# A change to a kernel

A Trainium2 kernel in raw Bass. Each change is traced through the code before it is run; then its result is given, and at the end why.

## The inputs

From the reference program:

~~~python
D_MODEL = 1024
BATCH = 1
SEQ = 2048
DEPTH = 1
CTX_LEN = 256
GRID_W = 64
EXPAND = 2
MIX_WIDTH = EXPAND * D_MODEL
HGRN_WIDTH = MIX_WIDTH // 2
FOURIER_WIDTH = MIX_WIDTH - HGRN_WIDTH
HGRN_HEAD_DIM = 128
HGRN_HEADS = HGRN_WIDTH // HGRN_HEAD_DIM
FOURIER_GROUPS = 4
FOURIER_GROUP_DIM = FOURIER_WIDTH // FOURIER_GROUPS
IN_WIDTH = 5 * HGRN_WIDTH + 2 * FOURIER_WIDTH
CHUNK = 32
POS_BASE = 10000.0
EPS = 1e-6
F_MIN = 1e-6
kernel_name = "hybrid_hgrn2_fnet_prefix"
F32 = jnp.float32
_drawn_inputs = setup_inputs
def setup_inputs(seed: int = 0) -> dict:
    key = jax.random.key(seed)
    ks = jax.random.split(key, 14)
    d = D_MODEL
    nrm = lambda k, s: jax.random.normal(k, s, dtype=F32)
    return {
        "x": nrm(ks[0], (BATCH, SEQ, d)),
        "c": nrm(ks[1], (BATCH, d)),
        "ctx": nrm(ks[2], (BATCH, CTX_LEN, d)),
        "c_ctx": nrm(ks[3], (d,)),
        "norm_w": 1.0 + 0.02 * nrm(ks[4], (DEPTH, d)),
        "w_ada": 0.5 * d ** -0.5 * nrm(ks[5], (DEPTH, d, 3 * d)),
        "b_ada": 0.01 * nrm(ks[6], (DEPTH, 3 * d)),
        "w_in": d ** -0.5 * nrm(ks[7], (DEPTH, d, IN_WIDTH)),
        "lower_bounds": 1.0 + 0.1 * nrm(ks[8], (2, DEPTH, HGRN_WIDTH)),
        "hgrn_norm_w": 1.0 + 0.02 * nrm(ks[9], (DEPTH, HGRN_WIDTH)),
        "w_fourier": FOURIER_GROUP_DIM ** -0.5 * nrm(ks[10], (DEPTH, FOURIER_GROUPS, FOURIER_GROUP_DIM, FOURIER_GROUP_DIM)),
        "b_fourier": 0.01 * nrm(ks[11], (DEPTH, FOURIER_WIDTH)),
        "w_out": MIX_WIDTH ** -0.5 * nrm(ks[12], (DEPTH, MIX_WIDTH, d)),
        "final_norm_w": 1.0 + 0.02 * nrm(ks[13], (d,)),
    }
def setup_inputs(seed=0):
    import zlib
    import numpy as np
    out = dict(_drawn_inputs(seed))
    spreads = {}
    factors = {'ctx': 51.148,
     'c_ctx': 64.0,
     'norm_w': 8.0,
     'b_ada': 8.0,
     'hgrn_norm_w': 27.864,
     'b_fourier': 51.017,
     'final_norm_w': 7.815}
    for name, (base, spread) in spreads.items():
        noise = np.random.default_rng([zlib.crc32(name.encode()), seed]).standard_normal(out[name].shape)
        drawn = base * np.exp(spread * noise) if base else spread * noise
        out[name] = __import__('jax').numpy.asarray(drawn.astype(out[name].dtype))
    for name, factor in factors.items():
        out[name] = (out[name] * factor).astype(out[name].dtype)
    return out
~~~

## The kernel

This version passes the check below. Parts that the changes do not touch are left out, as marked.

~~~python
from contextlib import ExitStack
from dataclasses import dataclass
import concourse.bass as bass
import numpy as np
from concourse import mybir
from concourse.alu_op_type import AluOpType as ALU
F32 = mybir.dt.float32
F32R = mybir.dt.float32r
U8 = mybir.dt.uint8
ACT = mybir.ActivationFunctionType
AX = mybir.AxisListType
P = 128
D = 1024
SEQ = 2048
CTX = 256
GRID_W = 64
KT = D // P
HEADS = 8
# ... lines 19 to 25 left out
NG = SEQ // GRP
# ... lines 27 to 31 left out
def mm3(nc, out, st_hi, st_lo, mv_hi, mv_lo, start, stop):
    nc.tensor.matmul(out, st_hi, mv_hi, start=start, stop=False)
    nc.tensor.matmul(out, st_hi, mv_lo, start=False, stop=False)
    return nc.tensor.matmul(out, st_lo, mv_hi, start=False, stop=stop)
def mm3_by_columns(nc, out, st_hi, st_lo, mv_hi, mv_lo, stop):
    n = out.shape[-1]
    for st, mv in ((st_hi, mv_hi), (st_hi, mv_lo), (st_lo, mv_hi)):
        for cols in (slice(0, n // 2), slice(n // 2, n)):
            last = nc.tensor.matmul(out[:, cols], st, mv[:, cols], start=False, stop=stop and st is st_lo and cols.stop == n)
    return last
# ... lines 42 to 46 left out
class Room:
# ... lines 48 to 53 left out
    def clear(self, pool, but=()):
# ... lines 55 to 60 left out
    def at(self, name, shape, offset, dt=F32):
        return self.nc.alloc_sbuf_tensor_at(f"{self.stage}_{name}", shape, dt, offset=offset)
    def slab(self, name, size):
        self.sb(name, [P, size], U8)
# ... lines 65 to 80 left out
W = 256
H_GROUP = KT * GRP * 4
N_BLOCKS = HG // W
KB = 1024
WORK = 78 * KB
HALF_LINE = 64
@dataclass
class Handover:
# ... lines 89 to 99 left out
    stored: list
# ... lines 101 to 107 left out
    all_stored: int
def front(nc, block, r, work, spare, bank, x_rows, ctx_rows, w_ada, w_in, conds, b_ada, b_ada_cols, norm_w_cols, bounds_cols, row_codes, col_code, masks_in,
          ident, masks, one_minus_lb, h_base, h_hi, h_lo, states, value_rows, tokens, waves_even, waves_odd, waves_mid, middle, middle_col, pair_stored, mid_here, pieces, gate_row):
    H = D // 2
    CT = CTX // P
    NB = N_BLOCKS
    HC = KT * CTX * 4
    VALUE_BLOCK = (0, 1, 5, 14)
    BLOCK_V3, BLOCK_F, BLOCK_Q = 6, 12, 13
    HOME = (0, 1, 0, 0, 0, 0, 1, 1, 1, 1, 1, 1, 0, 1, 0)
    def block_c(h):
        return 2 + h if h < 3 else 4 + h
    EVENS, ODDS = 3, 2
    EVEN_N, ODD_N = (HALF + 2) // EVENS, HALF // ODDS
    E_STEPS, STEPS = EVENS * KT, (EVENS + ODDS) * KT
    FILLS = [*((0, f) for f in range(KT + 1)), (1, KT), *((1, f) for f in range(KT)), (2, KT), (2, 0), (3, KT), *((2, f) for f in range(1, KT))]
    WAVE_FILL = len(FILLS)
    FIRST_FILL = WAVE_FILL + (EVENS + ODDS) * FG
    UNITS = 3 * NG
    LAST_FILL = FIRST_FILL + UNITS
    WAVE_STORE = 3 * KT
    FIRST_STORE = WAVE_STORE + (EVENS + ODDS) * FG
    LAST_STORE = FIRST_STORE + UNITS
    WAVE_BANKS = (0, 1, 2, 3, 5, 6, 7)
    def wave_bank(n_fill):
        return bank[WAVE_BANKS[(n_fill - WAVE_FILL) % len(WAVE_BANKS)]]
    def fill_of(n, f):
        return LAST_FILL + f if n == NB - 1 and f < KT else FILLS.index((n, f))
    def store_of(n, f):
        return LAST_STORE + f if n == NB - 1 else KT * n + f
# ... lines 138 to 144 stand in the diff
    lo = [r.at("lo0", [P, KT, W], work + 16384, F32R), r.at("lo1", [P, KT, W], work + 36864, F32R)]
    out = [r.at(f"out{i}", [P, 2, W], work + 24576 + 2048 * i) for i in range(2)]
    rows_sc = r.at("rows_sc", [P, GRP], work + 24576)
    stage0 = [r.at(f"stage{b}", [P, D], work + 28672 + 4096 * b) for b in range(4)]
    TMP = 3
    tmp = [r.at(f"tmp{i}", [P, GRP], work + 45056 + 2048 * i) for i in range(TMP)]
    col = r.at("col", [P, H], work + 51200)
    junk = r.at("junk", [P, D], work + 53248)
    v_ctx = r.at("v_ctx", [P, CT, HG], work + 45056)
    key = r.at("key", [P, 2, CTX], work + 53248)
    gate = r.at("gate", [P, 2, CTX], work + 55296)
    key_t = r.at("key_t", [P, 2, CT, P], work + 57344)
    state = r.at("state", [P, 2, P], work + 59392)
    little = work + 76 * KB
    w_raw = [r.at(f"w_raw{i}", [P, FG, 2 * P], at) for i, at in enumerate((spare, spare + 4 * KB, work + 60 * KB, work + 64 * KB))]
    w_fold, w_low = ([r.at(f"{n}{k}", [P, FG, P], work + (30 + 4 * k) * KB, dt) for k in range(KT)] for n, dt in (("w_fold", F32), ("w_low", F32R)))
    w_high = [r.at(f"w_high{k}", [P, FG, P], work + (28 + 4 * k) * KB, F32R) for k in range(KT)]
    w_odd = [r.at(f"w_odd{k}", [P, FG, P], work + 2 * k * KB) for k in range(KT)]
    w_mid = r.at("w_mid", [P, KT, 2 * FG], spare + 11712, F32R)
    even_at, odd_at = ([work + at * KB + HALF_LINE for at in places] for places in ((68, 72, 16, 20), (68, 72, 60, 64)))
    token_hi = [[r.at(f"token_hi{o}{i}", [P, GRP], at, F32R) for i, at in enumerate(places)] for o, places in enumerate((even_at, odd_at))]
    token_raw, token_lo = ([[r.at(f"{n}{o}{i}", [P, GRP], at + 2 * KB, dt) for i, at in enumerate(places)]
                            for o, places in enumerate((even_at, odd_at))] for n, dt in (("token_raw", F32), ("token_lo", F32R)))
    here = [r.at(f"here{i}", [P, GRP], spare + 2 * KB * i) for i in range(2)]
    both = [r.at(f"both{i}", [P, GRP], spare + (4 + 2 * i) * KB) for i in range(2)]
    there = r.at("there", [P, GRP + 1], spare + 8 * KB)
    mid_out = r.at("mid_out", [2 * FG, EVEN_N], spare + 10304)
    mid_rows = r.at("mid_rows", [FG, HALF + 2], spare)
# ... lines 173 to 180 left out
    stage_c = [r.at(f"stage_c{b}", [P, D], hc_base + HC + 4096 * b) for b in range(CT)]
    row0 = [r.at(f"row0{b}", [P, H], h_base + 2048 * b) for b in range(4)]
    row2 = [r.at(f"row2{b}", [P, H], hc_base + 2048 * b) for b in range(4)]
# ... lines 184 to 203 left out
    stored = [r.sem(f"stored{i}") for i in range(2)]
# ... lines 205 to 234 left out
    def slot(s):
# ... lines 236 to 273 left out
    def _(sp):
# ... lines 275 to 307 left out
        def load_tokens(s):
# ... lines 309 to 314 left out
            sp.dma_start(slot(s)[1][:, 0:n], tokens[odd][k * P:(k + 1) * P, at:at + n]).then_inc(token_here[s % 4], DMA)
# ... lines 316 to 374 left out
    def _(v):
# ... lines 376 to 384 left out
        def split_rows(g):
            for k in range(KT):
                e = g * KT + k
                v.wait_ge(modulated, e + 1)
                nc.vector.tensor_copy(h_hi[g][:, k, :], tmp[e % TMP][:]).then_inc(split_hi, 1)
                v.wait_ge(split_hi, e + 1)
                nc.vector.tensor_tensor(h_lo[g][:, k, :], tmp[e % TMP][:], h_hi[g][:, k, :].bitcast(F32),
# ... lines 392 to 401 left out
        def split_block(p, landed, size=W):
            b = HOME[p]
            v.wait_ge(w_here, landed * DMA)
            nc.vector.tensor_copy(hi[b][:, :, 0:size], raw[:, :, 0:size]).then_inc(hi_done, 1)
            v.wait_ge(hi_done, p + 1)
            nc.vector.tensor_tensor(lo[b][:, :, 0:size], raw[:, :, 0:size], hi[b][:, :, 0:size].bitcast(F32),
                                    ALU.subtract).then_inc(lo_done, 1)
        def weigh(h):
# ... lines 410 to 412 left out
            for d in range(2):
                last = nc.vector.tensor_scalar(key[:, d, :], key[:, d, :], one_minus_lb[:, d, h:h + 1], None, ALU.mult)
# ... lines 415 to 430 left out
        def pair_tokens(i):
# ... lines 432 to 434 left out
            nc.vector.tensor_tensor(here[b][:], h_hi[g][:, k, :].bitcast(F32), h_lo[g][:, k, :].bitcast(F32), ALU.add)
            if g:
                nc.vector.tensor_tensor(there[:, GRP:GRP + 1], h_hi[3][:, k, 0:1].bitcast(F32), h_lo[3][:, k, 0:1].bitcast(F32), ALU.add)
            nc.vector.tensor_tensor(there[:, 0:GRP], h_hi[3 - g][:, k, :].bitcast(F32), h_lo[3 - g][:, k, :].bitcast(F32),
# ... lines 439 to 467 left out
        def tokens_low(s):
            odd, j, k = step_of(s)
            high, whole, low = slot(s)
            n = loaded_columns(s)
            v.wait_ge(token_high_done, s + 1)
            if not odd and n < EVEN_N:
                nc.vector.tensor_copy(high[:, n:EVEN_N], h_hi[2][:, k, 0:EVEN_N - n])
                nc.vector.tensor_copy(low[:, n:EVEN_N], h_lo[2][:, k, 0:EVEN_N - n])
# ... lines 476 to 488 left out
        nc.vector.tensor_scalar(one_minus_lb[:], lb_inv[:], -1.0, 1.0, ALU.mult, ALU.add).then_inc(lb_done, 1)
# ... lines 490 to 589 left out
    def _(act):
# ... lines 591 to 617 left out
        def evacuate_rows(n, f):
# ... lines 619 to 621 left out
            wait_count(act, stored[o], n_store // 2 * DMA)
# ... lines 623 to 628 left out
            act.dma_start(token_rows[:, 2 * f:2 * f + 2, n * W:(n + 1) * W], out[o][:]).then_inc(stored[o], DMA)
# ... lines 630 to 641 left out
        def tokens_high(s):
            n = loaded_columns(s)
            act.wait_ge(token_here[s % 4], (s // 4 + 1) * DMA)
            nc.scalar.activation(slot(s)[0][:, 0:n], slot(s)[1][:, 0:n], ACT.Copy).then_inc(token_high_done, 1)
# ... lines 646 to 655 left out
        def evacuate_wave(turn, group):
# ... lines 657 to 659 left out
            n_fill, n_store = WAVE_FILL + FG * turn + group, WAVE_STORE + FG * turn + group
# ... lines 661 to 663 left out
            act.wait_ge(stored[o], n_store // 2 * DMA)
            nc.scalar.activation(flat, wave_bank(n_fill)[:, 0:size], ACT.Copy).then_inc(evacuated, 1)
            act.wait_ge(evacuated, n_fill + 1)
            act.dma_start(rows_out[group * P:(group + 1) * P, j * size:(j + 1) * size], flat).then_inc(stored[o], DMA)
        def evacuate_first(name, unit):
            n_fill, n_store = FIRST_FILL + unit, FIRST_STORE + unit
            o, group = n_store % 2, unit % NG
            act.wait_ge(product, n_fill + 1)
            act.wait_ge(stored[o], n_store // 2 * DMA)
# ... lines 673 to 675 left out
            act.dma_start(pieces[name][0:P, group * GRP:(group + 1) * GRP], flat).then_inc(stored[o], DMA)
# ... lines 677 to 699 left out
        act.dma_start(masks[:], masks_in).then_inc(masks_in_sem, DMA)
# ... lines 701 to 779 left out
        for group in range(FG):
            evacuate_wave(EVENS + ODDS - 1, group)
        for unit in range(NG):
            evacuate_first("key_f", unit)
        for unit in range(NG, 2 * NG):
            evacuate_first("key_b", unit)
            if unit == NG:
                mid_rows_high()
        for unit in range(2 * NG, 3 * NG):
            evacuate_first("query", unit)
# ... lines 790 to 792 left out
    def _(pe):
# ... lines 794 to 813 left out
        def rows_fill(n, f, p):
# ... lines 815 to 819 left out
            for u in range(2):
                t = 2 * f + u
                at = slice(t % TPG * P, (t % TPG + 1) * P) if f < KT else slice(u * P, (u + 1) * P)
                a_hi, a_lo = (h_hi[t // TPG], h_lo[t // TPG]) if f < KT else (hc_hi, hc_lo)
                for k in range(KT):
                    last = mm3(nc, bank[n_fill % 4][:, u * W:(u + 1) * W], a_hi[:, k, at], a_lo[:, k, at],
                               hi[b][:, k, :], lo[b][:, k, :], k == 0, k == KT - 1)
            last.then_inc(product, 1)
        def first_values(g):
# ... lines 829 to 832 left out
            for k in range(KT):
                pe.wait_ge(split_done, g * KT + k + 1)
                for f in (2 * g, 2 * g + 1):
                    for u in range(2):
                        at = slice((f % 2 * 2 + u) * P, (f % 2 * 2 + u + 1) * P)
                        last = mm3(nc, bank[f % 2 * 2 + u][:, 0:W], h_hi[g][:, k, at], h_lo[g][:, k, at],
                                   hi[b][:, k, :], lo[b][:, k, :], k == 0, k == KT - 1)
# ... lines 840 to 843 left out
        def context_forget(h):
# ... lines 845 to 848 left out
            for d in range(2):
                for k in range(KT):
                    last = mm3(nc, ps_z[:, d, :], hi[b][:, k, d * P:(d + 1) * P], lo[b][:, k, d * P:(d + 1) * P],
# ... lines 852 to 877 left out
        def first_unit(p, at, unit):
            b, n_fill, group = HOME[p], FIRST_FILL + unit, unit % NG
            if unit % NG == 0:
                pe.wait_ge(lo_done, p + 1)
            pe.wait_ge(evacuated, n_fill - 3)
            for k in range(KT):
                operands = (bank[n_fill % 4][:], hi[b][:, k, at:at + P], lo[b][:, k, at:at + P], h_hi[group][:, k, :], h_lo[group][:, k, :])
                if k and unit >= 2 * NG:
                    last = mm3_by_columns(nc, *operands, k == KT - 1)
                else:
                    last = mm3(nc, *operands, k == 0, k == KT - 1)
            last.then_inc(product, 1)
        def wave_step(s):
            odd, j, k = step_of(s)
            size = ODD_N if odd else EVEN_N
            high, whole, low = slot(s)
# ... lines 894 to 897 left out
            for group in range(FG):
                n_fill = WAVE_FILL + FG * turn + group
                if k == 0:
                    pe.wait_ge(evacuated, n_fill - (3 if turn == 0 else len(WAVE_BANKS) - 1))
                    if turn == 1 and group == 0:
                        pe.wait_ge(key_t_copied, HEADS)
                        pe.wait_ge(s_copied, HEADS)
                done = mm3(nc, wave_bank(n_fill)[:, 0:size], w_high[k][:, group, :], w_low[k][:, group, :], high[:, 0:size], low[:, 0:size],
                           k == 0, k == KT - 1)
                if k == KT - 1:
                    done.then_inc(product, 1)
            if not odd:
# ... lines 910 to 913 left out
                done = nc.tensor.matmul(ps_mid[0:FG, :], w_mid[:, k, 0:FG], low[:, 0:size], start=False, stop=k == KT - 1)
            if not odd or k < KT - 1:
                done.then_inc(step_done, 1)
# ... lines 917 to 981 left out
        for unit in range(NG):
            first_unit(BLOCK_F, 0, unit)
        residual_gate(0)
        for unit in range(NG, NG + 2):
            first_unit(BLOCK_F, P, unit)
        residual_gate(1)
        for unit in range(NG + 2, 2 * NG):
            first_unit(BLOCK_F, P, unit)
        for unit in range(2 * NG, 2 * NG + 3):
            first_unit(BLOCK_Q, 0, unit)
# ... lines 992 to 997 left out
    return Handover(z_done=z_done, sig_done=sig_done, key_t_copied=key_t_copied, s_done=s_done, s_copied=s_copied, s_out=s_out,
                    gate_row_done=gate_row_done, gate_added=gate_added, gate_out=gate_out, product=product, evacuated=evacuated,
                    stored=stored, masks_in=masks_in_sem, mid_here=mid_here, wave_fills=FIRST_FILL, first_fills=LAST_FILL, all_fills=LAST_FILL + KT,
                    keys_stored=(FIRST_STORE + 2 * NG) // 2 * DMA, queries_stored=(FIRST_STORE + UNITS) // 2 * DMA,
                    all_stored=(LAST_STORE + KT) // 2 * DMA)
BASE = 8
MID = BASE // 2
LEVELS = (BASE, 16, 32, 64)
MASKED = 3
def score_masks():
    s, t = np.arange(P)[:, None], np.arange(P)[None, :]
    masks = np.zeros((P, 2, MASKED, P), np.uint8)
    for d in range(2):
        a, b = (s, t) if d == 0 else (P - 1 - s, P - 1 - t)
        masks[:, d, 0] = (a // BASE == b // BASE) & (a <= b)
        masks[:, d, 1] = (b // BASE % 2 == 1) & (a // BASE == b // BASE - 1)
        masks[:, d, MASKED - 1] = a // 16 < b // 16
    return masks
@dataclass
class Leaving:
    product: list
    proj_done: object
    proj_copied: object
    proj_stored: list
    key_t_copied: list
    o_copied: list
    o_stored: list
    w_here: object
    all_products: int
    all_units: int
    units_of_head: int
    steps: int
    outputs: object
    rows_out: object
    chain: object
def heads(nc, block, r, front_room, work, spare, bank, handed, w_in, one_minus_lb, ident, masks, h_hi, h_lo, states, value_rows, scratch, o_rows):
    PROD, OPS, GATED, CHAIN, TOT = 8, 6, 7, 5, 5
    KEYS_T, INC, OUT = 6, 7, 8
    BANK_OF = (1, 2, 2, 2)
    PARTS = [slice(at, at + 32) for at in range(0, P, 32)]
    PIECE_SLOT = (0, 1, 0, 1, 0)
    PIECES_OF = [[(name, h + 1) for name in OF_NEXT] + [(name, h) for name in OF_THIS] for h in range(HEADS - 2)]
    PIECES_OF += [[(name, HEADS - 1) for name in OF_NEXT] + [("gate_f", HEADS - 2)],
                  [("gate_a", HEADS - 2)] + [(name, HEADS - 1) for name in OF_THIS]]
# ... lines 1042 to 1051 stand in the diff
    def tiles(n, offset):
        return r.at(n, [P, TPG, P], offset)
    raw = r.at("raw", [P, KT, P], HC)
    hi = [r.at(f"hi{b}", [P, KT, P], at, F32R) for b, at in enumerate((HC + 2 * row, GATE_W))]
    lo = [r.at(f"lo{b}", [P, KT, P], at, F32R) for b, at in enumerate((HC + 4 * row, GATE_W + 2 * row))]
    projected = [piece(f"projected{b}", at) for b, at in enumerate((QUERY_W, GATE_W + 6 * row))]
    query = [piece(f"query{d}", VALUES + (6 + d) * row) for d in range(2)]
    key = [piece(f"key{d}", HC + (6 + d) * row) for d in range(2)]
    PLANES_AT = (RAW, spare + 3 * row)
    two_planes = lambda n, offset: r.at(n, [P, 2, GRP], offset)
    query_planes = [two_planes(f"query_planes{d}", PLANES_AT[d] + d * row) for d in range(2)]
    key_planes = [two_planes(f"key_planes{d}", PLANES_AT[d] + (1 - d) * row) for d in range(2)]
    query_far = [query_planes[d][:, d, :] for d in range(2)]
    key_far = [key_planes[d][:, 1 - d, :] for d in range(2)]
    query_turned = [query_planes[d][:, 1 - d, :] for d in range(2)]
    key_turned = [key_planes[d][:, d, :] for d in range(2)]
    value = [[tiles(f"value{d}{b}", at + d * row) for b, at in enumerate((VALUES, GATE_W + 4 * row))] for d in range(2)]
    gate = [piece(f"gate{d}", VALUES + (2 + d) * row) for d in range(2)]
    inverse = [piece(f"inverse{d}", VALUES + (4 + d) * row) for d in range(2)]
    first_half = [piece(f"first_half{d}", QUERY_W + (1 + d) * row) for d in range(2)]
    key_t = [tiles(f"key_t{d}", QUERY_W + (3 + d) * row) for d in range(2)]
    state = [r.at(f"state{d}", [P, TPG + 1, P], QUERY_W + 5 * row + d * (TPG + 1) * P * 4) for d in range(2)]
    total = [r.at(f"total{d}", [P, 2 * GRP // BASE], QUERY_W + 15 * KB + d * KB // 2) for d in range(2)]
    near = [tiles(f"near{d}", at) for d, at in enumerate((GATE_W + 7 * row, LITTLE))]
    score = [tiles(f"score{g}", spare + g * row if g < NG - 1 else RAW + 3 * row) for g in range(NG)]
    o = [tiles(f"o{d}", OUT_ROWS + d * row) for d in range(2)]
    ps_proj = bank[4:6]
# ... lines 1079 to 1131 left out
        at = 2 * GRP // BASE - 2 * GRP // b
        return total[d][:, at:at + GRP // b]
    def halves_at(h, g, slot):
        return sum(map(len, SLOTS_OF[h][:g])) + SLOTS_OF[h][g].index(slot) if slot in SLOTS_OF[h][g] else None
# ... lines 1136 to 1139 left out
    def outputs(pe, h, g):
        n, b = NG * h + g, g % 2
        for d in range(2):
            wait_count(pe, copied[d], MASKED * n + MASKED)
            wait_count(pe, chained[d], CHAIN * n + TPG)
            for t in range(TPG):
# ... lines 1146 to 1148 left out
                done = nc.tensor.matmul(ps[d][2][:, t, :], tile(query_far[d], t), state[d][:, before, :], start=g < NG // 2, stop=True)
            done.then_inc(product[d], 1)
    def rows_out(act, h, g):
        n = NG * h + g
        for d in range(2):
            wait_count(act, product[d], PROD * n + OUT)
            wait_count(act, o_stored[d], n * DMA)
            if n == 0:
                for sem in handed.stored:
                    act.wait_ge(sem, handed.all_stored)
            nc.scalar.activation(o[d][:], ps[d][2][:], ACT.Copy).then_inc(o_copied[d], 1)
        for d in range(2):
            wait_count(act, o_copied[d], n + 1)
            t = group_of(d, g) * GRP
            act.dma_start(o_rows[d][t:t + GRP, bass.ds(h * P, P)].rearrange("(t p) n -> p t n", p=P),
                          o[d][:]).then_inc(o_stored[d], DMA)
    def chain(v, h, g):
        n = NG * h + g
        for j in range(TPG):
            for d in range(2):
                t = j if d == 0 else TPG - 1 - j
                wait_count(v, chained[d], CHAIN * n + j + 1)
                if j == 0:
                    wait_count(v, product[d], PROD * n + INC)
                    wait_count(v, totalled[d], TOT * n + TOT)
                nc.vector.scalar_tensor_tensor(state[d][:, j + 1, :], state[d][:, j, :], total_of(d, P)[:, j:j + 1],
                                               ps[d][1][:, t, :], ALU.mult, ALU.add).then_inc(chained[d], 1)
    @block.gpsimd
    def _(pool):
        def turn(h, first=0):
            for j, (name, head) in list(enumerate(PIECES_OF[h]))[first:]:
                wait_count(pool, lo_done, FIRST_PIECE[h] + j)
                pool.dma_start(raw[:], w_view[:, :, bass.ds(PIECES[name][0] + head * P, P)]).then_inc(w_here, DMA)
        pool.wait_ge(handed.product, handed.wave_fills)
        name, head = PIECES_OF[0][0]
        pool.dma_start(raw[:], w_view[:, :, bass.ds(PIECES[name][0] + head * P, P)]).then_inc(w_here, DMA)
        pool.wait_ge(handed.product, handed.first_fills)
        for d in range(2):
            pool.memset(first_half[d][:], 0.0).then_inc(near_cleared, 1)
        pool.wait_ge(handed.product, handed.all_fills)
        pool.wait_ge(handed.gate_out, N_BLOCKS * DMA)
        for d in range(2):
            pool.memset(near[d][:], 0.0).then_inc(score_cleared, 1)
        turn(0, first=1)
        for h in range(1, HEADS - 1):
            turn(h)
            if h == 2:
                for d in range(2):
                    pool.wait_ge(product[d], PROD * NG * h)
                    pool.wait_ge(o_stored[d], NG * h * DMA)
                front_room.clear(pool)
        turn(HEADS - 1)
    @block.sync
    def _(sp):
        def start_state(h):
            for d in range(2):
                wait_count(sp, chained[d], CHAIN * NG * h)
                sp.dma_start(state[d][:, TPG, :], states[d][bass.ds(h * P, P), :]).then_inc(start_here[d], DMA)
        def load(h, g, parts=("key", "value", "query"), after=None):
            for d in range(2):
                t = group_of(d, g) * GRP
                if "key" in parts:
                    if after is not None:
                        wait_count(sp, product[d], PROD * after + 1)
                        wait_count(sp, operand[d], OPS * after + 2)
                    sp.dma_start(key[d][:], scratch[key_names[d]][bass.ds(h * P, P), t:t + GRP]).then_inc(key_here[d], DMA)
            for d in range(2):
                t = group_of(d, g) * GRP
                sem, b = loaded[d][g % 2], g % 2
                if "value" in parts:
                    sp.dma_start(value[d][b][:], value_rows[t:t + GRP, bass.ds(h * P, P)].rearrange("(t p) n -> p t n", p=P)
# ... lines 1220 to 1222 left out
        def first_loads():
            for o_stage in range(2):
                sp.wait_ge(handed.stored[o_stage], handed.keys_stored)
            sp.wait_ge(handed.z_done, HEADS)
            sp.wait_ge(handed.s_done, HEADS)
            load(0, 0, ("key", "value"))
            for o_stage in range(2):
                sp.wait_ge(handed.stored[o_stage], handed.queries_stored)
            sp.wait_ge(handed.s_out, HEADS * 2 * DMA)
            load(0, 0, ("query",))
            sp.wait_ge(handed.product, handed.first_fills)
            start_state(0)
            sp.wait_ge(handed.gate_row_done, N_BLOCKS)
            sp.wait_ge(handed.product, handed.all_fills)
            for o_stage in range(2):
                sp.wait_ge(handed.stored[o_stage], handed.all_stored)
            sp.wait_ge(handed.gate_out, N_BLOCKS * DMA)
        def turn(h, last):
            if h:
                start_state(h)
            for g in range(NG):
                if g == NG - 1 and last:
                    break
                if g < NG - 1:
                    load(h, g + 1, after=NG * h + g)
                else:
                    for b in range(2):
                        wait_count(sp, proj_stored[b], (FIRST_UNIT[h] // 2 + 6) * DMA)
                    load(h + 1, 0, after=NG * h + g)
        first_loads()
        for h in range(HEADS - 1):
            turn(h, False)
# ... lines 1255 to 1261 stand in the diff
                return
            unit, half = n // 2, n % 2
            j, group = unit // NG, unit % NG
            b = PIECE_SLOT[j]
            if group == 0 and half == 0:
                wait_count(pe, lo_done, FIRST_PIECE[h] + j + 1)
            if half == 0:
                if unit < 2:
                    wait_count(pe, proj_copied, FIRST_UNIT[h])
# ... lines 1271 to 1282 stand in the diff
            for d in range(2):
                wait_count(pe, operand[d], OPS * n + 2 + i)
                if i == 0:
                    wait_count(pe, chained[d], CHAIN * n)
                else:
                    wait_count(pe, o_copied[d], n)
                for t in range(TPG):
                    for part in PARTS:
                        done = nc.tensor.matmul(meeting(ps[d][BANK_OF[i]][part, t, part], d, LEVELS[i]), tile(key_far[d], t)[:, part],
                                                meeting(tile(query_far[d], t)[:, part], d, LEVELS[i]), start=True, stop=True)
                done.then_inc(product[d], 1)
        def step(h, g, last):
            n, b = NG * h + g, g % 2
            project_half(h, g, 0)
            for d in range(2):
                wait_count(pe, loaded[d][b], (2 * h + g // 2 + 1) * LOADS * DMA)
                wait_count(pe, operand[d], OPS * n + 1)
                for t in range(TPG):
                    for part in PARTS:
                        for half, keys in enumerate((first_half[d], key[d])):
                            done = nc.tensor.matmul(half_block(ps[d][0][part, t, part], d, half), tile(keys, t)[:, part],
                                                    half_block(tile(query[d], t)[:, part], d, half), start=True, stop=True)
                done.then_inc(product[d], 1)
            if n == 0:
                pe.wait_ge(handed.evacuated, handed.all_fills)
            level_in_parts(n, 0)
            for slot in range(1, 3):
                project_half(h, g, slot)
            level_in_parts(n, 1)
            for slot in range(3, 5):
                project_half(h, g, slot)
            for d in range(2):
                wait_count(pe, operand[d], OPS * n + 4)
            for t in range(TPG):
                for pair in range(2):
                    for d in range(2):
                        s, q = (2 * pair, 2 * pair + 1) if d == 0 else (2 * pair + 1, 2 * pair)
                        done = nc.tensor.matmul(ps[d][2][PARTS[s], t, PARTS[q]], tile(key_far[d], t)[:, PARTS[s]], tile(query_far[d], t)[:, PARTS[q]],
                                                start=True, stop=True)
                        if t == TPG - 1 and pair == 1:
                            done.then_inc(product[d], 1)
            for d in range(2):
                wait_count(pe, operand[d], OPS * n + 5)
            for t in range(TPG):
                for side in range(2):
                    for d in range(2):
                        done = nc.tensor.matmul(ps[d][2][PARTS[2 * d + side], t, (1 - d) * 64:(2 - d) * 64], joint_key(d)[:, 2 * t + d, side, :],
                                                joint_query(d)[:, 2 * t + 1 - d, :, :], start=True, stop=True)
                        if t == TPG - 1 and side == 1:
                            done.then_inc(product[d], 1)
            for slot in range(5, 8):
                project_half(h, g, slot)
            for d in range(2):
                wait_count(pe, operand[d], OPS * n + OPS)
                wait_count(pe, copied[d], MASKED * n + 1)
                wait_count(pe, returned[d], 2 * (n + 1))
                for t in range(TPG):
                    done = nc.tensor.transpose(ps[d][0][:, t, :], tile(key_far[d], t), ident[:])
                done.then_inc(product[d], 1)
            project_half(h, g, 8)
            for d in range(2):
                wait_count(pe, key_t_copied[d], n + 1)
                wait_count(pe, copied[d], MASKED * n + 2)
                for t in range(TPG):
                    done = nc.tensor.matmul(ps[d][1][:, t, :], key_t[d][:, t, :], value[d][b][:, t, :], start=True, stop=True)
                done.then_inc(product[d], 1)
# ... lines 1349 to 1351 left out
        pe.wait_ge(handed.sig_done, HEADS)
        pe.wait_ge(handed.gate_added, N_BLOCKS)
        pe.wait_ge(handed.key_t_copied, HEADS)
        pe.wait_ge(handed.s_copied, HEADS)
# ... lines 1356 to 1361 left out
    def _(act):
        def split_high(h, j):
# ... lines 1364 to 1366 left out
            nc.scalar.activation(hi[PIECE_SLOT[j]][:], raw[:], ACT.Copy).then_inc(hi_done, 1)
# ... lines 1368 to 1371 left out
        def evacuate(h, g, slot):
            n = halves_at(h, g, slot)
            if n is None or n % 2 == 0:
                return
            unit = n // 2
            j, group = unit // NG, unit % NG
            name, head = PIECES_OF[h][j]
            wait_count(act, proj_done, FIRST_UNIT[h] + unit + 1)
            wait_count(act, proj_stored[unit % 2], (FIRST_UNIT[h] // 2 + unit // 2) * DMA)
            nc.scalar.activation(projected[unit % 2][:], ps_proj[unit % 2][:], PIECES[name][1],
                                 scale=PIECES[name][2]).then_inc(proj_copied, 1)
            wait_count(act, proj_copied, FIRST_UNIT[h] + unit + 1)
            act.dma_start(scratch[name][bass.ds(head * P, P), group * GRP:(group + 1) * GRP],
                          projected[unit % 2][:]).then_inc(proj_stored[unit % 2], DMA)
            if group == 0 and j + 1 < len(PIECES_OF[h]):
                split_high(h, j + 1)
        def step(h, g, last):
            n = NG * h + g
            for slot in range(5):
                evacuate(h, g, slot)
# ... lines 1392 to 1397 left out
            for slot in range(5, 9):
                evacuate(h, g, slot)
# ... lines 1400 to 1414 left out
    def _(v):
        def split_low(h, j):
            wait_count(v, hi_done, FIRST_PIECE[h] + j + 1)
            b = PIECE_SLOT[j]
            nc.vector.tensor_tensor(lo[b][:], raw[:], hi[b][:].bitcast(F32), ALU.subtract).then_inc(lo_done, 1)
        def split_due(h, g, level):
            for j in range(len(PIECES_OF[h]) - 1):
                step, slot = [(i, slot) for i, slots in enumerate(SLOTS_OF[h]) for slot in slots][2 * NG * j + 2]
                if (step, 1 if slot < 3 else 2 if slot < 5 else 5 if slot > 6 else 4) == (g, level):
# ... lines 1424 to 1430 left out
        def join_scores(h, g):
            n = NG * h + g
            for d in range(2):
                whole = score[group_of(d, g)]
                v.wait_ge(copied[d], MASKED * n + 1)
                v.wait_ge(copied[1 - d], MASKED * (NG * h + NG - 1 - g) + MASKED)
                nc.vector.tensor_tensor(whole[:], whole[:], near[d][:], ALU.add).then_inc(joined[d], 1)
        def copy_scores(d, g, c, bank):
            into = near[d] if c == 0 and g >= NG // 2 else score[group_of(d, g)]
            dst, mask, src = into[:], masks[:, d, c:c + 1, :], ps[d][bank][:]
# ... lines 1441 to 1443 left out
        def prepare(h, g, part):
            n, b = NG * h + g, g % 2
            for d in range(2):
                if part == 0:
                    wait_count(v, key_here[d], (n + 1) * DMA)
                    nc.vector.tensor_scalar(key[d][:], key[d][:], one_minus_lb[:, d, bass.ds(h, 1)], None,
# ... lines 1450 to 1480 left out
        def far_operands(h, g):
            n = NG * h + g
            for d in range(2):
# ... lines 1484 to 1490 left out
                wait_count(v, copied[d], MASKED * n)
                nc.vector.tensor_tensor(total_of(d, BASE), f[:, :, 0], f[:, :, BASE - 1], ALU.mult).then_inc(totalled[d], 1)
        def next_level(n, d, i):
# ... lines 1494 to 1516 left out
            wait_count(v, copied[d], MASKED * n + min(i, MASKED - 1))
            nc.vector.tensor_tensor(total_of(d, 2 * size), tot[:, :, 0, 0], tot[:, :, 1, 0], ALU.mult).then_inc(totalled[d], 1)
        def step(h, g, last):
            n, b = NG * h + g, g % 2
            ends = last and g == NG - 1
            if g < NG // 2:
                if n == 0:
                    v.wait_ge(handed.mid_here, 5 * DMA)
                clear_scores(h, g)
            if n == 0:
                v.wait_ge(score_cleared, 2)
                v.wait_ge(handed.masks_in, DMA)
# ... lines 1529 to 1547 left out
            for d in range(2):
                if g >= NG // 2:
                    v.wait_ge(joined[d], NG // 2 * h + g - NG // 2 + 1)
                else:
                    wait_count(v, copied[d], MASKED * n + 1)
# ... lines 1553 to 1565 left out
            for d in range(2):
                copy_scores(d, g, MASKED - 1, 2)
# ... lines 1568 to 1585 left out
        nc.vector.tensor_copy(hi[0][:], raw[:]).then_inc(hi_done, 1)
        split_low(0, 0)
        v.wait_ge(handed.s_done, HEADS)
# ... lines 1589 to 1592 left out
        v.wait_ge(handed.gate_row_done, N_BLOCKS)
# ... lines 1594 to 1627 left out
def tail(nc, block, r, heads_room, base, bank, left, ident, tables_in, chan_in, sign_cols_in, sign_row_in, w_fourier, b_cols_in, waves_even, waves_odd, middle, middle_col, gate_f, gate_a, y_f,
         x_rows, row_codes, col_code, w_out, o_rows, gate_row, hgrn_cols_in, final_norm_w, out_rows):
    CC = FC // P
    H = D // 2
    F_FIRST = 6
    FOLD, SMALL_W, TAB = 0, 64 * KB + HALF_LINE, 80 * KB + 2 * HALF_LINE
    PARTS, ROWS, LITTLE = 144 * KB + 2 * HALF_LINE, 176 * KB + 3 * HALF_LINE, 204 * KB + 3 * HALF_LINE
    TAB_PLACE = (0, 2, 1, 3)
    def at(name, shape, offset, dt=F32):
        return r.at(name, shape, base + offset, dt)
# ... lines 1638 to 1644 left out
    fold_hi, fold_lo = (at(n, [P, SEQ], FOLD + HALF_LINE + 33280 + 8 * KB * i, F32R) for i, n in enumerate(("fold_hi", "fold_lo")))
    fold = at("fold", [P, SEQ], FOLD + HALF_LINE + 33280 + 16 * KB)
    mid_st = at("mid_st", [MID_K, HALF], FOLD + HALF_LINE + 33280 + 24 * KB, F32R)
    mid_w = at("mid_w", [MID_K, FC], FOLD + 33280 + 28 * KB + 2 * HALF_LINE, F32R)
    mid_w_whole = at("mid_w_whole", [FG, FC], FOLD + 33280 + 29 * KB + 2 * HALF_LINE)
# ... lines 1650 to 1654 left out
    cw_hi, cw_lo = (at(n, [P, 2, FC], SMALL_W + HALF_LINE + (8 + 4 * i) * KB, F32R) for i, n in enumerate(("cw_hi", "cw_lo")))
# ... lines 1656 to 1660 left out
    raw_sign_row, sign_row = at("raw_sign_row", [1, 2], LITTLE + 2 * KB + 288), at("sign_row", [1, 2], LITTLE + 2 * KB + 320, F32R)
    mid_hi, mid_lo = (at(n, [1, FC], LITTLE + i * KB, F32R) for i, n in enumerate(("mid_hi", "mid_lo")))
    sign_cols = at("sign_cols", [P, QT, 2], LITTLE + 2 * KB, F32R)
    raw_sign = at("raw_sign", [P, QT, 2], LITTLE + 2 * KB + 32)
    mid_in = at("mid_in", [P, 1], LITTLE + 2 * KB + 352)
    mid_col = at("mid_col", [FG, 1], LITTLE + 2 * KB + 384)
    b_cols = at("b_cols", [P, FW // P], LITTLE + 2 * KB + 64)
    def w_slot(k):
        return FOLD + HALF_LINE + (k - KT) * 8 * KB if k >= KT else TAB + (2 * TAB_PLACE[k // 2] + k % 2) * 8 * KB
# ... lines 1670 to 1680 left out
    res_gate, fnw, work, tmp = (at(n, [P, D], ROWS + (8 + 4 * i) * KB) for i, n in enumerate(("res_gate", "fnw", "work", "tmp")))
    row, col = (at(n, [P, H], ROWS + (24 + 2 * i) * KB) for i, n in enumerate(("row", "col")))
    hn = at("hn", [P, HEADS], LITTLE + 2 * KB + 96)
    eps = at("eps", [P, 1], LITTLE + 2 * KB + 128)
    stat = at("stat", [P, 3, HEADS], LITTLE + 2 * KB + 160)
    fin = at("fin", [P, 3], LITTLE + 2 * KB + 256)
# ... lines 1687 to 1693 left out
        return (r.sem(n) for n in names)
# ... lines 1695 to 1699 left out
    g_here, stored = ([r.sem(f"{n}{c}") for c in range(CC)] for n in ("g_here", "stored"))
# ... lines 1701 to 1763 left out
        r.clear(pool, but=LATE)
        heads_room.clear(pool, but=LATE)
    @block.sync
    def _(sp):
# ... lines 1768 to 1771 left out
        def load_u(n):
            group = slice(n * P, (n + 1) * P)
            sp.dma_start(u[0][n % 2][:], waves_even[group, 0:HALF + 1]).then_inc(u_here[n % 2], DMA)
            sp.dma_start(u[1][n % 2][:, 0:HALF], waves_odd[group, :]).then_inc(u_here[n % 2], DMA)
# ... lines 1776 to 1780 left out
        def store_y(n, c):
            at = n * FC + c * P
            sp.wait_ge(y_gated, 2 * n + c + 1)
            sp.dma_start(y_f[at:at + P, :], g[c][:]).then_inc(stored[c], DMA)
# ... lines 1785 to 1822 left out
        for n in range(FG):
# ... lines 1824 to 1829 left out
            else:
                sp.wait_ge(p_done, 8 * FG)
                for c in range(CC):
                    sp.wait_ge(stored[c], (FG - 1) * DMA)
                load_f(0)
                load_f(1)
            for c in range(CC):
                store_y(n, c)
                if n < FG - 1:
                    sp.wait_ge(stored[c], (n + 1) * DMA)
# ... lines 1840 to 1846 left out
        for c in range(CC):
            sp.wait_ge(stored[c], FG * DMA)
# ... lines 1849 to 1873 left out
    def _(v):
# ... lines 1875 to 1961 left out
        def reduce_squares(t):
            v.wait_ge(squared, t + 1)
            wait_count(v, inverted, t)
            nc.vector.tensor_reduce(stat[:, 0, :], by_head(work[:]), AX.X, ALU.add).then_inc(reduced, 1)
# ... lines 1966 to 2098 left out
    def _(act):
# ... lines 2100 to 2145 left out
        def square(t):
            act.wait_ge(summed, t + 1)
            wait_count(act, reduced, t)
            nc.scalar.activation(work[:], o[0][t % 2][:], ACT.Square).then_inc(squared, 1)
# ... lines 2150 to 2222 left out
        act.wait_ge(stored[0], FG * DMA)
# ... lines 2224 to 2250 left out
    def _(pe):
        def channel_weights(n):
# ... lines 2253 to 2257 left out
            for i in range(2):
                for half in (slice(0, P), slice(P, FC)):
                    for k in range(CC):
                        done = nc.tensor.matmul(ps_w[i][:, 0, half], chan[:, i, k, :], w[:, k, half],
                                                start=k == 0, stop=k == CC - 1)
                if i:
                    for half in (slice(0, P), slice(P, FC)):
                        for k in range(CC):
                            done = nc.tensor.matmul(ps_mid_w[:, half], chan_mid[:, n, k, :], w[:, k, half],
                                                    start=k == 0, stop=k == CC - 1)
                done.then_inc(cw_done, 1)
# ... lines 2269 to 2275 left out
        def channels(n):
            if n:
                pe.wait_ge(top_copied, 2 * n)
            for f in range(8):
# ... lines 2280 to 2285 left out
                for t in range(2):
                    tile = f % 2 * 2 + t
                    at = slice(a * QUART + tile * P, a * QUART + (tile + 1) * P)
                    done = mm3(nc, ps_p[f % 4][:, t, :], fold_hi[:, at], fold_lo[:, at],
                               cw_hi[:, a // 2, :], cw_lo[:, a // 2, :], True, a >= 2)
                    if a < 2:
                        at = slice((1 - a) * QUART + tile * P, (1 - a) * QUART + (tile + 1) * P)
                        done = nc.tensor.matmul(ps_p[f % 4][:, t, :], mid_st[:, at], mid_w[:], start=False, stop=True)
                done.then_inc(p_done, 1)
        def waves(n, c):
# ... lines 2296 to 2300 left out
            for a in A_ORDER:
# ... lines 2302 to 2306 left out
                if a % 2:
                    for t in range(QT):
                        done = mm3(nc, ps_y[a][:], p_hi[a][:, t, ch], p_lo[a][:, t, ch], tab_hi[a][:, t, :], tab_lo[a][:, t, :],
                                   t == 0, t == QT - 1)
                else:
                    for i, out in enumerate((slice(0, EIGHTH), slice(EIGHTH, QUART))):
                        for t in range(QT // 2):
                            at = i * QT // 2 + t
                            done = mm3(nc, ps_y[a][:, out], p_hi[a][:, at, ch], p_lo[a][:, at, ch], tab_hi[a][:, t, out], tab_lo[a][:, t, out],
                                       t == 0, t == QT // 2 - 1 and (a, i) != (0, 0))
                        if a == i == 0:
                            nc.tensor.matmul(ps_y[0][:, out], mid_hi[0:1, ch], signs, start=False, stop=False)
                            done = nc.tensor.matmul(ps_y[0][:, out], mid_lo[0:1, ch], signs, start=False, stop=True)
                done.then_inc(y_done, 1)
# ... lines 2321 to 2328 left out
        def f_part(t, first, end):
# ... lines 2330 to 2333 left out
            for k in range(first, end):
                if t == 0:
                    pe.wait_ge(w_lo_done, k + 1)
                for j in range(2):
                    cols = slice(j * H, (j + 1) * H)
                    last = mm3(nc, ps_o[t % 3][j][:], f_hi[s][:, k, :], f_lo[s][:, k, :], w_hi[KT + k][:, cols], w_lo[KT + k][:, cols],
# ... lines 2340 to 2342 left out
        def a_part(t, half):
            pe.wait_ge(a_lo_done, t + 1)
            for i in range(half * KT // 2, (half + 1) * KT // 2):
# ... lines 2346 to 2348 left out
                for j in range(2):
                    cols = slice(j * H, (j + 1) * H)
                    last = mm3(nc, ps_o[t % 3][j][:], a_hi[a_set(t)][:, k, :], a_lo[a_set(t)][:, k, :], w_hi[k][:, cols], w_lo[k][:, cols],
# ... lines 2352 to 2390 left out
                turn_heads(t + 1)
            a_part(t, 1)
            if t == 0:
                f_part(2, F_FIRST, KT)
            elif t + 2 < NT:
                f_part(t + 2, 0, KT)
    return LATE
def program(nc, x, ctx, w_ada, b_ada, w_in, w_fourier, w_out, final_norm_w, conds, b_ada_cols, norm_w_cols, bounds_cols,
            hgrn_cols, b_fourier_cols, row_codes, col_code, masks_in, tables, chan_tables, sign_cols, sign_row, out):
    def scratch(name, shape):
        return nc.dram_tensor(name, shape, F32).ap()
    gate_row = scratch("residual_gate", (1, D))
    states = [scratch(f"context_state{d}", (HG, P)) for d in range(2)]
    value_rows = scratch("value_rows", (SEQ, HG))
    middle, middle_col = scratch("middle", (2 * FG, HALF)), scratch("middle_col", (FG, 1))
    tokens = [scratch(f"token_{name}", (D, HALF)) for name in ("sums", "differences")]
    waves_even, waves_odd, waves_mid = scratch("waves_even", (FG * P, HALF + 2)), scratch("waves_odd", (FG * P, HALF)), scratch("waves_mid", (2 * FG, HALF + 2))
    o_rows = [scratch(f"head_out{d}", (SEQ, HG)) for d in range(2)]
    pieces = {name: scratch(f"piece_{name}", (HG, SEQ)) for name in PIECES}
    y_f = scratch("fourier_out", (FW, SEQ))
    with Room(nc, "all") as r, Room(nc, "head") as heads_room:
        ident = r.sb("ident", [P, P])
        r.sb("lead", [P, HALF_LINE], U8)
        base = r.slab("room", TAIL_ROOM)
        spare = r.slab("spare", SPARE)
        pair_stored = [r.sem(f"pair_stored{i}") for i in range(2)]
        mid_here = r.sem("mid_here")
# ... lines 2418 to 2425 stand in the diff
            with Room(nc, "front") as front_room:
                handed = front(nc, block, front_room, work, spare, bank, x[0], ctx[0], w_ada, w_in, conds, b_ada, b_ada_cols, norm_w_cols,
                               bounds_cols, row_codes, col_code, masks_in, ident, masks, one_minus_lb, base, h_hi, h_lo, states,
                               value_rows, tokens, waves_even, waves_odd, waves_mid, middle, middle_col, pair_stored,
                               mid_here, pieces, gate_row)
                left = heads(nc, block, heads_room, front_room, work, spare, bank, handed, w_in, one_minus_lb, ident, masks, h_hi, h_lo,
                             states, value_rows, pieces, o_rows)
            with Room(nc, "tail") as tail_room:
                late = tail(nc, block, tail_room, heads_room, base, bank, left, ident, tables, chan_tables, sign_cols, sign_row,
                            w_fourier[0].rearrange("g c d -> (g c) d"), b_fourier_cols, waves_even, waves_odd, middle, middle_col,
                            pieces["gate_f"], pieces["gate_a"], y_f, x[0], row_codes, col_code, w_out, o_rows, gate_row, hgrn_cols, final_norm_w, out[0])
        with nc.Block() as block:
            @block.gpsimd
            def _(pool):
                for sem in (*late, *pair_stored, mid_here):
                    pool.sem_clear(sem)
def as_columns(v):
    return np.ascontiguousarray(np.asarray(v).reshape(-1, P).T)
def position_codes():
    quarter = D // 4
    omega = np.power(np.float32(10000.0), -np.arange(quarter, dtype=np.float32) / np.float32(quarter))
    def code(n):
        angle = (np.arange(n, dtype=np.float32)[:, None] * omega[None, :]).astype(np.float64)
        return np.concatenate([np.sin(angle), np.cos(angle)], axis=-1).astype(np.float32)
    return code(SEQ // GRID_W), code(GRID_W)
AS_GIVEN = ["x", "ctx", "w_ada", "b_ada", "w_in", "w_fourier", "w_out", "final_norm_w"]
def kernel(**inputs):
# ... lines 2453 to 2458 left out
    given |= {
# ... lines 2460 to 2465 left out
        "row_codes": np.repeat(row_code, GRID_W, axis=0), "col_code": col_code, "masks": score_masks(),
# ... lines 2467 to 2476 left out
~~~

## The check

Each version is built for the chip and then run in the instruction-level simulator with its race detector on. The run must end, and the outputs must be finite and agree with the reference within bounds. A version can fail by a data race, a semaphore race, a deadlock, NaN or inf, wrong values, a read of memory that it has not written, or a refusal by the build. The simulator fills memory that was never written with NaN and refuses most reads of bytes that still belong to an earlier tile.

## Change 1, to the kernel above

~~~diff
--- before.py
+++ after.py
@@ -138,7 +138,7 @@
     T_FILLS = NG * KT
     E_ALL = T_FILLS + KT
     TILES = NT + CT
-    hc_base = work + 60 * KB
+    hc_base = work + 60 * KB - HALF_LINE
     hc_hi, hc_lo = r.at("hc_hi", [P, KT, CTX], hc_base, F32R), r.at("hc_lo", [P, KT, CTX], hc_base + HC, F32R)
     raw = r.at("raw", [P, KT, W], work)
     hi = [r.at("hi0", [P, KT, W], work + 8192, F32R), r.at("hi1", [P, KT, W], work + 28672, F32R)]
@@ -1042,10 +1042,9 @@
     EIGHT = (0, 1, 3, 4, 5, 7, 8, 9)
     SLOTS_OF = [[tuple(range(10))] * NG] * (HEADS - 2) + [[EIGHT] * NG, [EIGHT] * (NG - 1) + [()]]
     FIRST_PIECE = [sum(map(len, PIECES_OF[:h])) for h in range(HEADS + 1)]
-    BY_COLUMNS = {(0, 0): 20, **{(h, 0): 22 for h in range(1, HEADS - 1)}, (HEADS - 2, 1): 10, (HEADS - 2, 2): 15,
-                  (HEADS - 1, 0): 22, (HEADS - 1, 1): 22, (HEADS - 1, 2): 10}
     FIRST_UNIT = [NG * n for n in FIRST_PIECE]
-    HC, VALUES, QUERY_W, RAW, GATE_W, OUT_ROWS, LITTLE = (work + i * KB for i in (60, 44, 28, 0, 8, 24, 76))
+    RAW = work
+    HC, VALUES, QUERY_W, GATE_W, OUT_ROWS, LITTLE = (work + HALF_LINE + i * KB for i in (60, 44, 28, 8, 24, 76))
     row = 2 * KB
     def piece(n, offset):
         return r.at(n, [P, GRP], offset)
@@ -1255,7 +1254,6 @@
         turn(HEADS - 1, True)
     @block.tensor
     def _(pe):
-        by_columns = {(h, g): BY_COLUMNS.get((h, g), 0) for h in range(HEADS) for g in range(NG)}
         def project_half(h, g, slot):
             n = halves_at(h, g, slot)
             if n is None:
@@ -1271,12 +1269,8 @@
                 else:
                     wait_count(pe, proj_copied, FIRST_UNIT[h] + unit - 1)
             for k in range(half * KT // 2, (half + 1) * KT // 2):
-                operands = (ps_proj[unit % 2][:], hi[b][:, k, :], lo[b][:, k, :], h_hi[group][:, k, :], h_lo[group][:, k, :])
-                if k and slot and by_columns[h, g] > 0:
-                    by_columns[h, g] -= 1
-                    done = mm3_by_columns(nc, *operands, k == KT - 1)
-                else:
-                    done = mm3(nc, *operands, k == 0, k == KT - 1)
+                done = mm3(nc, ps_proj[unit % 2][:], hi[b][:, k, :], lo[b][:, k, :], h_hi[group][:, k, :], h_lo[group][:, k, :],
+                           k == 0, k == KT - 1)
             if half == 1:
                 done.then_inc(proj_done, 1)
         def level_in_parts(n, i):
@@ -2418,8 +2412,8 @@
         bank = [r.ps(f"bank{i}") for i in range(8)]
         work = base + 128 * KB + 3 * HALF_LINE
         with Room(nc, "hidden") as s:
-            masks = s.at("masks", [P, 2, MASKED, P], work + WORK, U8)
-            one_minus_lb = s.at("one_minus_lb", [P, 2, HEADS], work + WORK + 2 * MASKED * P)
+            masks = s.at("masks", [P, 2, MASKED, P], work + WORK + HALF_LINE, U8)
+            one_minus_lb = s.at("one_minus_lb", [P, 2, HEADS], work + WORK + HALF_LINE + 2 * MASKED * P)
             h_hi = [s.at(f"h_hi{g}", [P, KT, GRP], base + g * H_GROUP, F32R) for g in range(NG)]
             h_lo = [s.at(f"h_lo{g}", [P, KT, GRP], base + (NG + g) * H_GROUP, F32R) for g in range(NG)]
         with nc.Block() as block:
~~~

### Trace

1. The diff in order.
 - Front: `hc_base` goes from `work + 60 * KB` to 64 bytes lower. `hc_hi`, `hc_lo`, `stage_c` and `row2` move with it.
 - Heads, constants: `BY_COLUMNS` goes. `RAW` stays at `work`. `HC, VALUES, QUERY_W, GATE_W, OUT_ROWS, LITTLE` each rise by `HALF_LINE` (64), and so does every tile placed from them.
 - Heads, tensor queue: the `by_columns` dictionary goes.
 - `project_half`: every k step uses `mm3` into `ps_proj[unit % 2]`. No wait or increment changes.
 - Program: `masks` and `one_minus_lb` rise by 64.

2. `project_half`. With `mm3` the first matmul has `start=True` when k = 0, and later ones accumulate over the same 512 columns. `mm3_by_columns` issued the same three products on two column halves, with `start=False`. The same sums go into the same bank, and `proj_done` still rides the last matmul under `if half == 1`. The output is 512 fp32 columns, one bank. No wait was removed. This hunk closes.

3. Front `hc` tiles. Sizes: `HC = KT*CTX*4` = 8192. `hc_hi` is at work+61376..69568 and `hc_lo` at 69568..77760. Is the new bottom edge, 61376..61440, used by a neighbour?
 - `state` starts at 59392 and takes 2*128*4 = 1024, so it ends at 60416. That is below 61376.
 - `w_fold[7]`/`w_low[7]` lie at (30+28) KB = 59392 and take 4*128*4 = 2048, so they end at 61440. They now overlap `hc_hi` by 64 bytes.
 - A write of `w_fold[7]` also covers `state`, so it must already follow the last state's use. That state comes from the last head's key, gate and `context_forget`, whose matmuls read `hc` as moving operand, and TensorE completes matmuls in program order. The statements that wait are left out, but the ordering that already protects `state` carries the `hc` reads with it. No fault can be taken from here.

4. Masks. `near[1]` is at `LITTLE` = work+76 KB+64 and takes 2048, ending at work+78 KB+64. `masks` now starts exactly there and takes 768 bytes; `one_minus_lb` takes 64. The end, relative to `base`, is 128 KB+192 + 78 KB+64 + 832 = 207 KB+64, where it was 207 KB. Does this stay inside the slab "room"? `TAIL_ROOM` is defined in lines left out. The question stays open and carries no weight.

5. `key[1]` is at HC+14 KB = work+74 KB+64, ending at work+76 KB+64. That covers the first 64 bytes of front's `little`. Are those bytes live? Front's odd token slot at 72 KB has `token_raw` at 74 KB+64, and its `ODD_N` = 512 columns fill 2048 bytes, also ending at 76 KB+64. So those bytes are already overwritten in the wave stage, before `load(0, 0, ("key", "value"))` waits for `keys_stored`. The tiles of `little` are left out; nothing printed shows a fault.

6. First `raw` load of heads: HC = work+60 KB+64, 4 KB. It coincides with the odd token slot at 60 KB+64. `pool.wait_ge(handed.product, handed.wave_fills)` puts it after all wave matmuls, which read that slot. It closes.

7. `VALUES` upward: value[0][0] starts at 44 KB+64, above front's `lo1` (36864+8192 = 45056 = 44 KB). `first_half` at 30 KB+64..34 KB+64 lies in `hi1` (28..36 KB). `HOME[BLOCK_Q]` is 1, and the memset waits for `first_fills`, when the query units have been multiplied; the last block has `HOME[14]` = 0. `state` at 38 KB+64 lies in `lo1`, under the same wait. These close.

8. `GATE_W` upward, against front's last block, which is still live in hi0 (8..16 KB), lo0 (16..24 KB) and `out` (out[0] at work+24576..26624, out[1] at 26624..28672).
 - `near[0]` is at `GATE_W + 7 * row` = 8 KB+64+14 KB = work+22592, with size 4*128*4 = 2048. It ends at work+24640.
 - out[0] starts at work+24576. The overlap is 64 bytes per partition, 16 floats. Before the change `near[0]` ended at exactly 24576 and touched only `lo0`.

9. Who writes `near[0]` first? The gpsimd block: `pool.wait_ge(handed.product, handed.all_fills)`, then `pool.wait_ge(handed.gate_out, N_BLOCKS * DMA)`, then `pool.memset(near[d][:], 0.0)`. `product` counts finished matmul fills. It releases lo0, which matmuls read, but says nothing of the last evacuations.

10. Who uses out[0] then? `evacuate_rows` fills `out[o][:]` from PSUM and sends `act.dma_start(token_rows[...], out[o][:]).then_inc(stored[o], DMA)`. Store numbers of the last block: `WAVE_STORE` 24, `FIRST_STORE` 24+20 = 44, `LAST_STORE` 44+12 = 56, so f = 0..7 gives 56..63. The visible `stored[o]` count of `n_store // 2` per buffer means alternation, so f = 6 (store 62) uses out[0]. Fills rotate over `bank[n_fill % 4]`, so fill 7 can finish while fill 6 is still being evacuated or its store is in flight. At `product` = `all_fills` the memset may start, while ScalarE writes out[0] or the DMA reads it.

11. Does `gate_out` close it? It counts residual-gate row stores, and three of those gate blocks are multiplied among the first units. Its issuing line is left out. The sync queue waits separately for `handed.stored[o_stage]` at `handed.all_stored` and for `handed.gate_out`, so one is not used as proof of the other. Even a gate store issued after store 62 would not prove that store 62 has landed: the Trainium skill, on DMA, states that completion is not FIFO per issuing engine. Only a wait on `stored[0]` would order the memset, and the printed gpsimd block has none.

12. Contrast: `OUT_ROWS` tiles `o[d]` also cover `out`, but `rows_out` has `act.wait_ge(sem, handed.all_stored)` when n == 0, so that access is ordered. `near[0]` was placed where such a wait was not needed, and has now moved onto out[0]. `projected[1]` (20 KB+64..22 KB+64) and value[.][1] stay inside lo0.

13. Weighing. The masks' end rests on an unseen constant. The firm fault is the GpSimd memset of `near[0]` against the last out[0] evacuation and its store: 64 bytes with no ordering wait. On an unlucky schedule zeros would also reach `value_rows`, but the unordered accesses come first. The forecast is a data race.

Verdict before the run: it fails with a data race (chance of passing: 6 in 100).

### Result

The version failed with a data race.

~~~text
RaceCondition: Single-core race (core 0)
WRITE(head_near0_5708) without proper synchronization with prior op READ(front_out0_67) that updates front_stored0 to 512, but this WRITE only waited on front_stored0 >= 464. The prior op is SDMA packets on HWDGE queue of Activation (qActDynamicHW) engines 0,1,2,3,4,5,6,7,8,9,10,11,12,13,14,15 (#87 on engine 0).
Prior Instruction I-2066 : ACT DMACopy wait:S[front_evacuated]>=67 out=[dt.float32@value_rows_set+1573632:[[1024, 128], [131072, 2], [1, 256]]] in=[dt.float32@front_out0_67_set:[[512, 128], [256, 2], [1, 256]]] queue=qActDynamicHW mode=Copy oob_is_err=True cce_op=AluOpType.bypass single_packet=False ant_dge_precooked=True  update:S[front_stored0]+=16
Current Instruction I-5725 :  PL Memset wait:S[front_gate_out]>=64 out=[dt.float32@head_near0_5708_set:[[512, 128], [1, 512]]] mode=Const constant=0  update:S[head_score_cleared]++1
~~~

## Trying a fix

Steps 8 to 11 found it. WRITE `head_near0` is the Pool memset; READ `front_out0` is store 62, which waits `front_evacuated` >= 67 and takes `front_stored0` to 32 * 16 = 512, `all_stored`. Pool is proven only 464, from store 58. Here it can wait for 512 itself.

~~~diff
--- before.py
+++ after.py
@@ -1187,4 +1187,5 @@
         pool.wait_ge(handed.product, handed.all_fills)
         pool.wait_ge(handed.gate_out, N_BLOCKS * DMA)
+        pool.wait_ge(handed.stored[0], handed.all_stored)
         for d in range(2):
             pool.memset(near[d][:], 0.0).then_inc(score_cleared, 1)
~~~

The count 512 is the last one of `front_stored0`, so the wait orders the memset after every store from `out[0]`, and through them every evacuation into it. Those stores need nothing from Pool at that point, and the semaphore is cleared by Pool itself only later. The remaining risk is a second 64-byte overlap among moved tiles, such as `near[1]` against tail's `sign_cols`, whose waits are left out. Chance of passing: 77 in 100.

The patched version passed the check.

The count 464 is the one that the evacuation for store 58 waits for; store 56 raises `front_stored0` to it. The pass confirms that the wait closes the reported race and that no further fault shows in this simulator; the patched version was not run on a chip. The patch cures the fault and keeps every moved tile. It gives up some overlap: the clear of `near[1]`, which does not touch `out[0]`, and the loads of `turn(0, first=1)` now also follow store 62. Clearing `near[1]` before the new wait would free that memset (not run).

## Why change 1 failed

The deciding rule is the Trainium skill's, on DMA: only the full completion count shows that a DMA has finished with its bytes. `product` counts multiplied fills. Before the change the old `near[0]` ended where `out[0]` starts, so the count was enough.

A run on the chip could give wrong values (not run): zeros could go out to `value_rows`, or a late evacuation could leave nonzero values in `near[0]`.

The trace in hindsight. Steps 8 to 10 decided it, and they hold. Step 11 doubted `gate_out`, and the message bears that out: the memset waited for it and was still not covered. Its sentence that only a wait on `stored[0]` would order the memset is too strict: a wait for an increment that is itself ordered after such a wait would also do. Step 4 left the end of `masks` open because `TAIL_ROOM` is not printed; the patched version keeps that placement and passes. Step 3 rested on left-out waits for `w_fold[7]` against `hc_hi`, and step 5 on the left-out tiles of `little`; the pass of the patched version shows no fault there in the simulator.

To carry over. When a change shifts a group of overlaid tiles by even 64 bytes, recompute both ends of every tile and, for each neighbour newly touched that is used before the moved tile, check that the first access through the moved tile is ordered after that neighbour's last use, read or write (for a neighbour used later, the reverse); a count of finished matmuls does not by itself cover the evacuation or the store of their result.
